# A change to a kernel

A Trainium2 kernel in raw Bass. Each change is traced through the code before it is run; then its result is given, and at the end why.

## The inputs

From the reference program:

~~~python
D_MODEL = 1024
BATCH = 1
SEQ = 256
DEPTH = 2
CHUNK = 64
EPS = 1e-6
GM_WIDTH = 1024
GM_GROUPS = 4
GM_BLOCK = 128
MLA_HEADS = 8
MLA_NOPE = 128
MLA_ROPE = 64
MLA_VDIM = 128
MLA_QK_DIM = MLA_NOPE + MLA_ROPE
MLA_Q_RANK = 384
MLA_KV_RANK = 256
MLA_WIDTH = MLA_HEADS * MLA_VDIM
ROPE_THETA = 10000.0
Q_BLOCK = 128
LRU_WIDTH = 1280
LRU_BLOCKS = 16
LRU_BW = LRU_WIDTH // LRU_BLOCKS
LRU_C = 8.0
CONV_W = 4
IN_SIZES = (GM_WIDTH, GM_WIDTH, GM_WIDTH, MLA_Q_RANK, MLA_KV_RANK, MLA_ROPE, MLA_WIDTH,
            LRU_WIDTH, LRU_WIDTH, D_MODEL, D_MODEL, D_MODEL)
N_IN = sum(IN_SIZES)
N_A = DEPTH // 2
N_B = DEPTH - N_A
POOL_WINDOWS = (2, 4, 8, 16)
POOL_GROUP = D_MODEL // len(POOL_WINDOWS)
N_HEADS = 16
HEAD_DIM = 64
N_KV_GROUPS = 4
HEADS_PER_GROUP = N_HEADS // N_KV_GROUPS
CMP_STRIDE = 16
CMP_LEN = 2 * CMP_STRIDE
CMP_HIDDEN = 128
SLC_BLOCK = 64
N_SELECT = 16
WINDOW = 512
Q_BLOCK_2 = 64
N_BRANCH = 3
ROPE_THETA_2 = 500000.0
ROT_DIM = HEAD_DIM // 4
D_FF = 2816
def setup_inputs(seed=0):
    out = dict(first_inputs(seed))
    for name, value in second_inputs(seed + 1).items():
        if name != "x":
            out[name + "_2"] = value
    return out
def setup_inputs(seed=0):
    import zlib
    import numpy as np
    out = dict(_drawn_inputs(seed))
    spreads = {}
    factors = {'gm_ln_g': 4.464,
     'gm_ln_b': 4.127,
     'gm_bs': 3.979,
     'mla_q_norm_g': 8.0,
     'mla_kv_norm_g': 8.0,
     'lru_b_a': 42.332,
     'lru_b_x': 24.612,
     'norm_kv_2': 8.0,
     'cmp_pos_k_2': 8.0,
     'cmp_pos_v_2': 4.129,
     'ffn_conv_b_2': 4.882,
     'norm_ple_2': 8.0}
    for name, (base, spread) in spreads.items():
        noise = np.random.default_rng([zlib.crc32(name.encode()), seed]).standard_normal(out[name].shape)
        drawn = base * np.exp(spread * noise) if base else spread * noise
        out[name] = __import__('jax').numpy.asarray(drawn.astype(out[name].dtype))
    for name, factor in factors.items():
        out[name] = (out[name] * factor).astype(out[name].dtype)
    return out
~~~

## The kernel

This version passes the check below. Parts that the changes do not touch are left out, as marked.

~~~python
import math
from collections import defaultdict
from contextlib import ExitStack
import numpy as np
import concourse.bass as bass
from concourse import mybir
F32 = mybir.dt.float32
F32R = mybir.dt.float32r
I32 = mybir.dt.int32
ACT = mybir.ActivationFunctionType
ALU = mybir.AluOpType
AX = mybir.AxisListType
P = 128
D = 1024
TOK = 256
TT = TOK // P
KT = D // P
# ... lines 18 to 24 left out
LT = LRU // P
# ... lines 26 to 38 left out
SW = 256
PIECE = 1024
RING = 6
# ... lines 42 to 47 left out
ROW2 = {}
_at = 2 * P
for _name, _n in (("mix", L * KT), ("kv", KT), ("ffn", L * KT), ("ple", L * KT), ("posk", 16), ("posv", 16)):
    ROW2[_name] = _at
# ... lines 52 to 79 left out
SLOTS = STEPS = weight_slots()
PROJ_C = [(0, 2), (2, 4), (6, 4)]
DOWN = [(0, 2)] + [(2 + 4 * n, 4) for n in range(5)]
def landed(piece):
    return 16 * sum(2 if SLOTS[p // 2] == (3, 2 * QKD) else 1 for p in range(piece % RING, piece + 1, RING))
def halves(k):
    return (0, (k + 1) // 2), ((k + 1) // 2, k)
# ... lines 87 to 140 left out
ROW = {}
# ... lines 142 to 159 left out
    def value(self, key, more=0):
        return self.n[key] + more
# ... lines 162 to 164 left out
    def taken(self, key, k=1):
        self.n[key] += k
        return self.n[key]
    def bank(self, ring, j=0):
        return (self.n[ring] + j) % 4 + (0 if ring == "J" else 4)
    def turn(self, ring, j=0):
        return (self.n[ring] + j) // 4 + 1
    def go(self, key, k):
        self.n[key] += k
def program(nc, slots, ins, out):
    ctx = ExitStack()
    with ctx:
        def sb(name, shape, dt=F32):
            return ctx.enter_context(nc.sbuf_tensor(name, shape, dt))
# ... lines 179 to 189 left out
        par = sb("par", [P, 7 * P])
        x = sb("x", [P, TT, D])
        h_hi = sb("h_hi", [P, KT, TOK], F32R)
        h_lo = sb("h_lo", [P, KT, TOK], F32R)
        m = sb("m", [P, KT, TOK])
        w_hi = [sb(f"w_hi{b}", [P, PIECE], F32R) for b in range(RING)]
        landing = overlay([(f"raw{b}", [P, PIECE], F32) for b in range(RING)])
        raw = [landing[f"raw{b}"] for b in range(RING)]
        w_lo = [sb(f"w_lo{b}", [P, PIECE], F32R) for b in range(RING)]
        diag = sb("diag", [P, TT, P])
        st = sb("st", [P, 10])
        cell = sb("cell", [P, 1])
        sink = sb("sink", [P, 1])
        hf = sb("hf", [P, 2, TOK])
        decay = sb("decay", [P, L, LT])
        dt1 = sb("dt1", [P, 4, L, LT])
        sm = sb("sm", [P, 4, 16])
        ln = sb("ln", [P, 8])
# ... lines 208 to 243 left out
        ps = [ctx.enter_context(nc.psum_tensor(f"bank{b}", [P, 512], F32)) for b in range(8)]
        sems = {n: ctx.enter_context(nc.semaphore(n)) for n in (
            [f"raw_full{b}" for b in range(RING)] + ["hi_done", "w_split", "w_begun"]
            + [f"full{b}" for b in range(8)] + [f"free{b}" for b in range(8)]
            + ["const_in", "const_first", "x_in0", "x_in1", "post_in", "final_in", "rows_zero", "rows_in", "rows_first", "par_ready", "x_part", "sq_part",
               "sq_bias", "root", "inverse", "diag_ready",  "mean_sq",
               "h_hi_done", "h_ready", "act_part", "dve_step", "act_step", "conv_ready", "cq_raw", "cq_f", "c_hi_done",
# ... lines 251 to 258 left out
        full, free = ([sems[f"{k}{b}"] for b in range(8)] for k in ("full", "free"))
        c = {k: cst[:, a:b] for k, (a, b) in CONST.items()}
        R, I, cqv, c_hi, c_lo, wg = o["R"], o["I"], o["cqv"], o["c_hi"], o["c_lo"], o["wg"]
# ... lines 262 to 270 left out
        QUARTERS = [(n, t) for n in range(2) for t in range(TT)]
        TOKEN_MAJOR = [(n, t) for t in range(TT) for n in range(2)]
        p_in, pf, p_hi, p_lo, pool_a, pt = (o[k] for k in ("p_in", "pf", "p_hi", "p_lo", "pool_a", "pt"))
        y2_hi, y2_lo, ua, ug, sg = (o[k] for k in ("y2_hi", "y2_lo", "ua", "ug", "sg"))
        cos2, sin2, vsw, gt, kcz, vcz = (o[k] for k in ("cos2", "sin2", "vsw", "gt", "kcz", "vcz"))
        q2, kr2, kz, w1, cc, w2, ge, kcd, ang, posi = (o[k] for k in (
            "q2", "kr2", "kz", "w1", "cc", "w2", "ge", "kcd", "ang", "posi"))
        T1, T0, Tc, t1T, t0T, tcT, TcP = (o[k] for k in ("T1", "T0", "Tc", "t1T", "t0T", "tcT", "TcP"))
        nm, sums, rg, cm, pb, om, otmp, rtmp = (o[k] for k in ("nm", "sums", "rg", "cm", "pb", "om", "otmp", "rtmp"))
# ... lines 280 to 340 left out
                def wide_square(label, t, c0):
                    for n in range(2):
                        for k in range(2):
                            load(k, rows_of(t, l, k * 4 * P, 4, c0 + n * 512, 512))
                        w.go("S", 2)
# ... lines 346 to 368 left out
            def ffn(l):
                for i in range(FT // 2):
                    for j in range(2):
                        load(j, rows_of(up, l, 0, KT, i * SW + j * FF, SW))
                    w.go("S", 2)
                for n in range(2):
                    for j, (k, tiles) in enumerate(DOWN):
                        load(j, rows_of(dn, l, k * P, tiles, n * 512, 512))
                    w.go("S", 6)
                for n in range(2):
                    for k in range(2):
                        load(k, rows_of(ins["ple_gate_2"], l, k * 4 * P, 4, n * 512, 512))
                    w.go("S", 2)
# ... lines 382 to 469 left out
            pool.wait_ge(sems["sq_part"], 4 + 8 * L)
# ... lines 471 to 474 left out
                .then_inc(sems["nsa_in"], 16)
            for n, (a, b) in enumerate((("cmp_w1_k_2", "cmp_w2_k_2"), ("cmp_w1_v_2", "cmp_w2_v_2"))):
                pool.dma_start(w1[:, n, :, :], ins[a].rearrange("(k p) n -> p k n", p=P)).then_inc(sems["nsa_in"], 16)
                for half in range(2 - n):
                    pool.dma_start(w2[:, n, half * 64:half * 64 + 64], ins[b]).then_inc(sems["nsa_in"], 16)
            pool.wait_ge(sems["sq_part"], 4 + 8 * L + 12)
            pool.memset(kz[:, :, :, :, :], 0.0).then_inc(sems["nsa_zero"], w.given("nsa_zero"))
            pool.wait_ge(sems["sq_part"], 4 + 8 * L + 16)
            pool.dma_start(final_b[:, :], ins["norm_final_2"].partition_broadcast(P)).then_inc(sems["final_in"], 16)
        @block.tensor
        def _(pe):
            w = Walk(pe, "pe")
            def half_ready(slot, half):
                piece, b, _ = piece_of(slot, half)
                pe.wait_ge(sems["w_split"], piece + 1)
                return b
            def begun(mm):
                mm.then_inc(sems["w_begun"], w.given("w_begun"))
            def three(out_, lh, ll, rh, rl, start, stop, begins=False):
                first = pe.matmul(out_, lh, rh, start=start, stop=False)
                if begins:
                    begun(first)
                pe.matmul(out_, lh, rl, start=False, stop=False)
                return pe.matmul(out_, ll, rh, start=False, stop=stop)
# ... lines 499 to 523 left out
            def queries(j, job):
                slot = w.n["S"] + j
                for half, n in ((0, 2), (1, 1)):
                    banks = [w.bank("J", job + 2 * half + t) for t in range(n)]
                    for t, bank in enumerate(banks):
                        pe.wait_ge(free[bank], w.turn("J", job + 2 * half + t))
# ... lines 530 to 537 left out
            def tokens(j, job, act, k0=0, start=True, stop=True, ready=None, tiles=KT, only=(0, 1)):
                slot = w.n["S"] + j
                k_tiles, n = SLOTS[slot]
                banks = [w.bank("J", job + t) for t in range(TT)]
                if start and 0 in only:
                    for t, bank in enumerate(banks):
                        pe.wait_ge(free[bank], w.turn("J", job + t))
                for half in only:
                    ka, kb = halves(k_tiles)[half]
                    b = half_ready(slot, half)
                    for k in range(ka, kb):
                        if ready:
                            pe.wait_ge(sems[ready], w.value(ready, k0 + k + 1 - tiles))
                        for t in range(TT):
                            hi, lo = (a[:, k0 + k, t * P:(t + 1) * P] for a in act)
                            cols = slice((k - ka) * n, (k - ka + 1) * n)
                            mm = three(ps[banks[t]][:, 0:n], hi, lo, w_hi[b][:, cols], w_lo[b][:, cols],
# ... lines 555 to 564 stand in the diff
                b = w.bank("K", j)
                pe.wait_ge(free[b], w.turn("K", j))
                return b
            def filled(ins, b):
                ins.then_inc(sems[f"full{b}"], 1)
                w.go("K", 1)
# ... lines 571 to 612 left out
            for l in range(L):
# ... lines 614 to 721 left out
                def half_wide(act):
                    for k in range(2):
                        tokens(k, 0, act, k0=4 * k, start=k == 0, stop=k == 1)
                    w.go("S", 2), w.go("J", 2)
# ... lines 726 to 762 left out
# ... lines 763 to 769 stand in the diff
                bs_ = [half_ready(w.n["S"], half) for half in range(2)]
                for u, (n, t) in enumerate(QUARTERS):
                    bank = w.bank("J", u)
                    pe.wait_ge(free[bank], w.turn("J", u))
                    for k in range(2):
                        hi, lo = (a[:, 2 * l + k, t * P:(t + 1) * P] for a in (p_hi, p_lo))
                        cols = slice(n * 512, (n + 1) * 512)
# ... lines 777 to 782 left out
            def pooled(g):
# ... lines 784 to 786 left out
                for t in range(TT):
                    for k in range(2):
                        pe.wait_ge(sems["h_ready"], w.value("h_ready", 2 * g + k + 1 - KT))
                        cols = slice((2 * (g % 2) + k) * SW, (2 * (g % 2) + k + 1) * SW)
                        tok = slice(t * P, (t + 1) * P)
                        mm = three(ps[bank][:, t * SW:(t + 1) * SW], h_hi[:, 2 * g + k, tok], h_lo[:, 2 * g + k, tok],
                                   w_hi[b][:, cols], w_lo[b][:, cols], k == 0, k == 1, g % 2 == 0 and t == 0 and k == 0)
                mm.then_inc(sems[f"full{bank}"], 1)
            for g in range(4):
# ... lines 796 to 802 stand in the diff
# ... lines 803 to 811 left out
            def ffn(l):
                if l:
                    ple_product(1)
                turn_x()
                for i in range(FT // 2):
                    features(0, 0, TWO, h, ready="h_ready")
                    features(1, 2, TWO, h)
# ... lines 819 to 831 stand in the diff
                assert w.n["K"] == k0 + NSA_AT[name], name
                return side()
# ... lines 834 to 843 left out
            def emptied(name):
                if name in LATE_SCORES:
                    b = w.bank("J", LATE_SCORES[name])
                    pe.wait_ge(free[b], w.turn("J", LATE_SCORES[name]) + 1)
# ... lines 848 to 861 stand in the diff
                features(j, 2 * j, TWO, h, ready=None if j else "h_ready")
            pe.wait_ge(sems["cc_ready"], w.taken("cc_ready"))
            b = job("hidden")
# ... lines 865 to 942 left out
            def combine2(g):
                b = score_job(f"C{g}")
                pe.wait_ge(sems["o_ready"], 2 * g + 2)
                for u in range(2):
                    pe.matmul(ps[b][:, u * TOK:(u + 1) * TOK], vcz[:, g, u * P:(u + 1) * P], tcT[:, g, :],
                              start=True, stop=False)
                    for qt in range(TT):
# ... lines 950 to 969 stand in the diff
            for t in range(TT):
                mm = pe.transpose(ps[b][:, 48 * t:48 * t + 48], gtT[0:48, t * P:(t + 1) * P], c["ident"][0:48, 0:48])
# ... lines 972 to 1014 left out
# ... lines 1015 to 1024 stand in the diff
        def _(act):
            w = Walk(act, "act")
            def hi(j, half, ahead=2):
                slot = w.n["S"] + j + ahead
                if slot < len(SLOTS):
                    piece, b, size = piece_of(slot, half)
                    act.wait_ge(sems[f"raw_full{b}"], landed(piece))
                    act.copy(w_hi[b][:, 0:size], raw[b][:, 0:size]).then_inc(sems["hi_done"], 1)
# ... lines 1033 to 1043 left out
            def square(n, t, src):
                act.activation(G_t[:, t, n * 512:(n + 1) * 512], src, ACT.Square,
                               accum_out=st[:, 2 * t + n:2 * t + n + 1]).then_inc(sems["sq_part"], w.given("sq_part"))
# ... lines 1047 to 1050 left out
            def square_bank(n, t, u):
                act.wait_ge(free[w.bank("J", u)], w.turn("J", u) + 1)
                square_x(n, t)
# ... lines 1054 to 1059 stand in the diff
                act.activation(st[:, 6 + t:7 + t], st[:, 2 * t + 1:2 * t + 2], ACT.Sqrt, bias=st[:, 4 + t:5 + t],
                               scale=1.0 / D).then_inc(sems["root"], w.given("root"))
            def split_h(gain, keep=False):
                for k in range(KT):
# ... lines 1064 to 1066 left out
                    else:
                        act.wait_ge(sems["h_ready"], w.value("h_ready", k - 3))
# ... lines 1069 to 1071 left out
                if keep:
                    act.wait_ge(sems["h_ready"], w.value("h_ready"))
# ... lines 1074 to 1076 left out
                    for k in range(4):
                        act.wait_ge(free[w.bank("K", k)], w.turn("K", k) + 1)
                w.go("K", KT // 2)
            act.wait_ge(sems["const_first"], 16)
            act.copy(sink[:, :], c["ident"][:, 0:1])
            for t in range(TT):
                act.wait_ge(sems[f"x_in{t}"], 16)
                for n in range(2):
                    square_x(n, t)
# ... lines 1086 to 1091 left out
            def root_yc(i, tile0):
                t = dyn(i, 1, tile0)
                act.wait_ge(sems["sqrt_ask"], w.taken("sqrt_ask"))
                act.activation(R[:, t, :], R[:, t, :], ACT.Sqrt).then_inc(sems["sqrt_done"], w.given("sqrt_done"))
            def high_yc(i, tile0):
                t = dyn(i, 1, tile0)
                act.wait_ge(sems["yc_f"], w.taken("yc_f"))
                act.copy(yc_hi[:, t, :], R[:, t, :]).then_inc(sems["yc_hi_done"], w.given("yc_hi_done"))
# ... lines 1100 to 1105 stand in the diff
                        act.wait_ge(sems["decay_part"], w.taken("decay_part"))
                        act.activation(dt1[:, 1, :, :], dt1[:, 0, :, :], ACT.Exp)\
# ... lines 1108 to 1118 left out
                for j, nt in enumerate((2, 1, 2)):
                    for n in range(2):
                        hi(j, n)
                    for n in range(nt):
                        b = w.bank("J", job)
                        act.wait_ge(full[b], w.turn("J", job))
                        act.activation(m[:, job, :], acc(b), ACT.Square).then_inc(sems["cq_raw"], w.given("cq_raw"))
# ... lines 1126 to 1269 left out
                gate("gc", None)
# ... lines 1271 to 1276 stand in the diff
                w.go("J", 4)
                evacuated_all()
                for n in range(2):
                    if n == 0:
                        high_merged(1)
                        if l == L - 1:
                            for j in range(L):
                                act.wait_ge(sems["pf_ready"], w.taken("pf_ready"))
                                for f in range(2):
# ... lines 1286 to 1321 stand in the diff
                            hi(s, n)
                            if s == n == 0:
                                act.wait_ge(sems["f_ready"], w.taken("f_ready", 2))
                            first_of("J", 2 * s + n, dst[:, n, :], ACT.Identity,
                                     bias=col(i * 2 + (conv_row(l, 3) + c0 + n)),
# ... lines 1327 to 1331 left out
                    for n in range(2):
                        act.wait_ge(sems["f_f"], w.taken("f_f"))
# ... lines 1334 to 1365 stand in the diff
                for t in tiles:
                    act.activation(h2_hi[:, t, :], m[:, t, :], ACT.Identity, scale=col(ROW2["mix"] + KT + t))\
# ... lines 1368 to 1432 left out
            def high_o(g):
# ... lines 1434 to 1436 left out
                act.copy(h_hi[:, 2 * g:2 * g + 2, :].rearrange("p a n -> p (a n)"), ps[b][:, :])\
                    .then_inc(sems["o_hi_done"], w.given("o_hi_done"))
            for i in range(3):
                query(i)
            act.activation(sink[:, :], c["eps"], ACT.Exp)
            exps2(0)
            exps2(1)
            query(3)
            turned2(0)
# ... lines 1446 to 1448 left out
            act.activation(Tc[:, :, :, :], Tc[:, :, :, :], ACT.Exp).then_inc(sems["tc_exp"], 1)
# ... lines 1450 to 1452 left out
                evac("K", at(f"ct{i}"), tcT[:, 2 * i:2 * i + 2, :].rearrange("p a n -> p (a n)"), width=512)
# ... lines 1454 to 1459 stand in the diff
            high_o(2)
# ... lines 1461 to 1470 stand in the diff
        @block.vector
        def _(dve):
            w = Walk(dve, "dve")
            def lo(j, half, ahead=2):
                slot = w.n["S"] + j + ahead
                if slot < len(SLOTS):
                    piece, b, size = piece_of(slot, half)
# ... lines 1478 to 1485 stand in the diff
                dve.wait_ge(sems["root"], w.taken("root"))
                dve.reciprocal(st[:, 8 + t:9 + t], st[:, 6 + t:7 + t]).then_inc(sems["inverse"], w.given("inverse"))
                dve.wait_ge(sems["inverse"], w.value("inverse"))
            def diagonal(t):
                inverse(t)
                dve.tensor_scalar(diag[:, t, :], c["ident"], st[:, 8 + t:9 + t], None, ALU.mult)\
                    .then_inc(sems["diag_ready"], w.given("diag_ready"))
            def biases(order=QUARTERS):
# ... lines 1494 to 1502 stand in the diff
                    dve.wait_ge(sems["h_hi_done"], w.taken("h_hi_done"))
                    dve.scalar_tensor_tensor(h_lo[:, k, :], ps[b][:, (k // 4) * TOK:(k // 4 + 1) * TOK], gain(k),
                                             h_hi[:, k, :].bitcast(F32), ALU.mult, ALU.subtract)\
                        .then_inc(sems["h_ready"], w.given("h_ready"))
                if not keep:
                    dve.wait_ge(sems["h_ready"], w.value("h_ready"))
                    for k in range(4):
                        dve.sem_inc(free[w.bank("K", k)], 1)
                w.go("K", KT // 2)
            def add_x_bank(n, t, u):
                b = w.bank("J", u)
                dve.wait_ge(full[b], w.turn("J", u))
                dve.tensor_tensor(x[:, t, n * 512:(n + 1) * 512], x[:, t, n * 512:(n + 1) * 512], ps[b][:, :], ALU.add)\
                    .then_inc(free[b], 1)
            def dyn(i, k, n):
                return bass.ds(i * k + n, 1)
            def rows_turned(u, r, n):
                b = w.bank("K", u)
                dve.wait_ge(full[b], w.turn("K", u))
# ... lines 1522 to 1528 stand in the diff
            low_h(lambda k: vec(0, "pre", k))
# ... lines 1530 to 1574 left out
            def finish(t):
                dve.wait_ge(sems["sqrt_done"], w.taken("sqrt_done"))
                dve.scalar_tensor_tensor(R[:, t, :], R[:, t, :], 2.0, rec[:, :, :], ALU.mult, ALU.mult)\
                    .then_inc(sems["dve_step"], w.given("dve_step"))
                dve.wait_ge(sems["dve_step"], w.value("dve_step"))
                dve.tensor_tensor(xc[:, t, :], R[:, t, :], xc[:, t, :], ALU.mult)
                dve.tensor_scalar(I[:, t, :], rec[:, :, :], 2.0, -1.0, ALU.mult, ALU.add)\
                    .then_inc(sems["dve_step"], w.given("dve_step"))
                dve.wait_ge(sems["dve_step"], w.value("dve_step"))
                dve.tensor_tensor_scan(R[:, t, :].rearrange("p a n -> p (a n)"),
                                            I[:, t, :].rearrange("p a n -> p (a n)"),
                                            xc[:, t, :].rearrange("p a n -> p (a n)"), 0.0, ALU.mult, ALU.add)\
                                                .then_inc(sems["dve_step"], w.given("dve_step"))
                dve.wait_ge(sems["dve_step"], w.value("dve_step"))
                dve.tensor_tensor(R[:, t, :], R[:, t, :], zc[:, t, :], ALU.mult)\
                    .then_inc(sems["yc_f"], w.given("yc_f"))
# ... lines 1591 to 1593 left out
                    .then_inc(sems["yc_ready"], w.given("yc_ready"))
# ... lines 1595 to 1600 stand in the diff
                            rows_turned(u, 1 + 2 * u, 2)
# ... lines 1602 to 1863 left out
                if l == L - 1:
# ... lines 1865 to 1872 left out
                    for n in range(L):
                        dve.wait_ge(sems["p_hi_done"], w.taken("p_hi_done"))
# ... lines 1875 to 1883 stand in the diff
                    b = w.bank("J", 2 * n + t)
                    dve.wait_ge(free[b], w.turn("J", 2 * n + t) + 1)
                    cols = slice(n * 512, (n + 1) * 512)
                    dve.scalar_tensor_tensor(x[:, t, cols], y_t[:, t, cols], st[:, 8 + t:9 + t], x[:, t, cols],
                                             ALU.mult, ALU.add).then_inc(sems["x_part"], w.given("x_part"))
# ... lines 1889 to 1891 left out
# ... lines 1892 to 1925 stand in the diff
                b = w.bank("J", g)
                dve.wait_ge(full[b], w.turn("J", g))
                dve.tensor_tensor(pt[:, :, g * SW:(g + 1) * SW], ps[b][:, :].rearrange("p (t n) -> p t n", t=TT),
# ... lines 1929 to 1945 stand in the diff
# ... lines 1946 to 1961 left out
                    for n in range(2):
                        dve.wait_ge(sems["f_hi_done"], w.taken("f_hi_done"))
                        t = dyn(i, 2, n)
                        dve.tensor_tensor(y2_lo[:, t, :], ua[:, n:n + 1, :], y2_hi[:, t, :].bitcast(F32),
# ... lines 1966 to 1988 stand in the diff
                        dve.tensor_tensor(m_t[:, t, cols], G_t[:, t, cols], m_t[:, t, cols], ALU.mult)\
                            .then_inc(sems["dve_step"], w.given("dve_step"))
# ... lines 1991 to 2012 stand in the diff
# ... lines 2013 to 2149 left out
                    dve.tensor_copy(dst, ps[b][:, :]).then_inc(free[w.bank("K", at(f"X{g}.{n}"))], 1)
# ... lines 2151 to 2172 left out
                dve.sem_inc(sems["o_split"], 1)
# ... lines 2174 to 2221 left out
            weigh2(3)
# ... lines 2223 to 2243 stand in the diff
    import concourse.bacc as _bacc
# ... lines 2245 to 2248 left out
    for name in INPUTS:
        a = _np.ascontiguousarray(inputs[name])
        arrays[f"in_{name}"] = a
        ins[name] = nc.dram_tensor(f"in_{name}", a.shape, _mybir.dt.from_np(a.dtype), kind="ExternalInput").ap()
    a = shape_constants()
    arrays["in_shape_constants"] = a
    ins["shape_constants"] = nc.dram_tensor("in_shape_constants", a.shape, _mybir.dt.float32, kind="ExternalInput").ap()
# ... lines 2256 to 2259 left out
~~~

## The check

Each version is built for the chip and then run in the instruction-level simulator with its race detector on. The run must end, and the outputs must be finite and agree with the reference within bounds. A version can fail by a data race, a semaphore race, a deadlock, NaN or inf, wrong values, a read of memory that it has not written, or a refusal by the build. The simulator fills memory that was never written with NaN and refuses most reads of bytes that still belong to an earlier tile.

## Change 1, to the kernel above

~~~diff
--- before.py
+++ after.py
@@ -555,10 +555,31 @@
                                        start and k == 0, stop and k == k_tiles - 1, k == ka and t == 0)
                             if stop and k == k_tiles - 1:
                                 mm.then_inc(sems[f"full{banks[t]}"], 1)
-            def wide_square(label, act, ready=None):
+            def tokens_in_turn(parts, job, act):
+                for t in range(TT):
+                    bank = w.bank("J", job + t)
+                    if parts[0][1] == 0:
+                        pe.wait_ge(free[bank], w.turn("J", job + t))
+                    for j, k0 in parts:
+                        slot = w.n["S"] + j
+                        k_tiles, n = SLOTS[slot]
+                        for half, (ka, kb) in enumerate(halves(k_tiles)):
+                            b = half_ready(slot, half)
+                            first_piece = (j, half) == (parts[0][0], 0)
+                            for k in range(ka, kb):
+                                hi, lo = (a[:, k0 + k, t * P:(t + 1) * P] for a in act)
+                                cols = slice((k - ka) * n, (k - ka + 1) * n)
+                                mm = three(ps[bank][:, 0:n], hi, lo, w_hi[b][:, cols], w_lo[b][:, cols],
+                                           k0 + k == 0, (j, k) == (parts[-1][0], k_tiles - 1),
+                                           k == ka and first_piece == (t == 0))
+                    mm.then_inc(sems[f"full{bank}"], 1)
+            def wide_square(label, act, ready=None, in_turn=False):
                 for n in range(2):
-                    for k in range(2):
-                        tokens(k, 2 * n, act, k0=4 * k, start=k == 0, stop=k == 1, ready=None if n else ready)
+                    if n and in_turn:
+                        tokens_in_turn([(0, 0), (1, 4)], 2, act)
+                    else:
+                        for k in range(2):
+                            tokens(k, 2 * n, act, k0=4 * k, start=k == 0, stop=k == 1, ready=None if n else ready)
                     w.go("S", 2)
                 w.go("J", 4)
             def side(j=0):
@@ -763,7 +784,8 @@
                 tokens(0, 0, h, stop=False, ready="m_ready", only=(1,))
                 tokens(1, 0, h, k0=4, start=False, ready="m_ready")
                 w.go("S", 2), w.go("J", 2)
-                half_wide(h)
+                tokens_in_turn([(0, 0), (1, 4)], 0, h)
+                w.go("S", 2), w.go("J", 2)
             w.go("f_ready", 2)
             def ple_product(l):
                 pe.wait_ge(sems["p_ready2"], l + 1)
@@ -796,7 +818,7 @@
                 pooled(g)
             w.go("S", 1), w.go("J", 4)
             pe.wait_ge(sems["pool_in"], 32)
-            for u, (n, t) in enumerate(QUARTERS):
+            for u, (n, t) in enumerate(TOKEN_MAJOR):
                 if t == 0:
                     for g in (2 * n, 2 * n + 1):
                         pe.wait_ge(free[w.bank("J", g)], w.turn("J", g))
@@ -819,13 +841,24 @@
                     w.go("S", 2), w.go("J", 4)
                 w.go("f_ready", FT)
                 for n in range(2):
-                    for j, (k, tiles) in enumerate(DOWN):
+                    for j, (k, tiles) in enumerate(DOWN[:4] if n else DOWN):
                         tokens(j, 2 * n, (y2_hi, y2_lo), k0=k, start=j == 0, stop=j == 5,
                                ready=None if n else "f_ready", tiles=FT)
+                    if n:
+                        tokens_in_turn([(4, DOWN[4][0]), (5, DOWN[5][0])], 2, (y2_hi, y2_lo))
                     w.go("S", 6)
                 w.go("J", 4)
+                if l == 0:
+                    pe.wait_ge(sems["nsa_in"], 96)
+                    filled(constant_term(side(), 1), w.bank("K"))
                 turn_x()
-                wide_square("ple", h, "h_ready")
+                wide_square("ple", h, "h_ready", in_turn=True)
+            def constant_term(b, n):
+                for k in range(16):
+                    mm = pe.matmul(ps[b][:, n:1 + n], w1[:, n, k, :],
+                                   par[:, ROW2["posv" if n else "posk"] + k:ROW2["posv" if n else "posk"] + k + 1],
+                                   start=(k == 0), stop=(k == 15))
+                return mm
             ffn(0)
             k0 = w.n["K"]
             def job(name):
@@ -848,14 +881,8 @@
                     return
                 n = k0 + NSA_AT[name]
                 pe.wait_ge(free[n % 4 + 4], n // 4 + 2)
-            pe.wait_ge(sems["nsa_in"], 96)
             b = job("bias")
-            for n in range(2):
-                for k in range(16):
-                    mm = pe.matmul(ps[b][:, n:1 + n], w1[:, n, k, :],
-                                   par[:, ROW2["posv" if n else "posk"] + k:ROW2["posv" if n else "posk"] + k + 1],
-                                   start=(k == 0), stop=(k == 15))
-            filled(mm, b)
+            filled(constant_term(b, 0), b)
             assert w.n["K"] == k0 + NSA_AT["norm0"]
             turn_x()
             for j in range(4):
@@ -950,20 +977,23 @@
                         mm = pe.matmul(ps[b][:, u * TOK + qt * P:u * TOK + (qt + 1) * P],
                                        om[:, g % 2, qt, u * P:(u + 1) * P], c["ident"], start=False, stop=qt == 1)
                 scored(f"C{g}", mm, b)
-            def project2(g):
-                pe.wait_ge(sems["o_split"], g + 1)
-                for half in range(2):
-                    k = 2 * g + half
-                    b = half_ready(w.n["S"] + g, half)
-                    for u, (n, t) in enumerate(QUARTERS):
-                        bank = w.bank("J", u)
-                        if k == 0:
-                            pe.wait_ge(free[bank], w.turn("J", u))
-                        cols = slice(n * 512, (n + 1) * 512)
-                        mm = three(ps[bank][:, :], h_hi[:, k, t * P:(t + 1) * P], h_lo[:, k, t * P:(t + 1) * P],
-                                   w_hi[b][:, cols], w_lo[b][:, cols], k == 0, k == KT - 1, u == 0)
-                        if k == KT - 1:
-                            mm.then_inc(sems[f"full{bank}"], 1)
+            def project2(groups, order, turn=None):
+                for g in groups:
+                    pe.wait_ge(sems["o_split"], g + 1)
+                    for half in range(2):
+                        k = 2 * g + half
+                        b = half_ready(w.n["S"] + g, half)
+                        for at, (n, t) in enumerate(order):
+                            u = QUARTERS.index((n, t))
+                            bank = w.bank("J", u)
+                            if k == 0:
+                                pe.wait_ge(free[bank], w.turn("J", u))
+                            begins = at == 0 and (turn is None or (k == 2 * groups[0]) == (turn == 0))
+                            cols = slice(n * 512, (n + 1) * 512)
+                            mm = three(ps[bank][:, :], h_hi[:, k, t * P:(t + 1) * P], h_lo[:, k, t * P:(t + 1) * P],
+                                       w_hi[b][:, cols], w_lo[b][:, cols], k == 0, k == KT - 1, begins)
+                            if k == KT - 1:
+                                mm.then_inc(sems[f"full{bank}"], 1)
             query(0)
             b = job("gates")
             pe.wait_ge(free[gate_job % 4], gate_job // 4 + 2)
@@ -1015,10 +1045,11 @@
             combine2(2)
             values2(3)
             w.go("J", 13)
-            project2(0)
+            project2([0], QUARTERS)
             combine2(3)
-            for g in (1, 2, 3):
-                project2(g)
+            project2([1], QUARTERS)
+            for t in range(TT):
+                project2([2, 3], [(0, t), (1, t)], t)
             w.go("S", 4), w.go("J", 4)
             ffn(1)
         @block.scalar
@@ -1054,6 +1085,8 @@
             def square_part(n, t):
                 act.wait_ge(sems["x_part"], w.taken("x_part"))
                 square_x(n, t)
+            def preload(func):
+                act.activation(sink[:, :], c["eps"], func)
             def root(t):
                 act.wait_ge(sems["sq_part"], w.value("sq_part"))
                 act.wait_ge(sems["sq_bias"], w.taken("sq_bias"))
@@ -1100,6 +1133,7 @@
             for l in range(L):
                 if l:
                     split_h(lambda k: vec(l, "pre", k))
+                    hi(-1, 0), hi(-1, 1)
                 for i in range(5):
                     if l == 0 and i == 1:
                         w.go("K", 3)
@@ -1271,6 +1305,7 @@
                 for n in range(2):
                     for j in range(3):
                         if n == 1 and j == 2:
+                            preload(ACT.Sqrt)
                             high_merged(0)
                         hi(j, 0), hi(j, 1)
                     w.go("S", 3)
@@ -1286,36 +1321,41 @@
                                     ins_ = act.copy(p_hi[:, 2 * j + f, :], pf[:, 2 * j + f, :])
                                 ins_.then_inc(sems["p_hi_done"], w.given("p_hi_done"))
                             w.go("K", 2)
-                    hi(0, 0), hi(0, 1), hi(1, 0), hi(1, 1)
+                    hi(0, 0), hi(0, 1)
+                    if n == 0:
+                        hi(1, 0), hi(1, 1)
                     for t in range(TT):
                         b = w.bank("J", 2 * n + t)
                         act.wait_ge(full[b], w.turn("J", 2 * n + t))
                         square(n, t, ps[b][:, :])
                         if n:
                             root(t)
+                            square_part(0, t)
+                            square_part(1, t)
                     w.go("S", 2)
                 w.go("J", 4)
-                for n, t in TOKEN_MAJOR:
-                    square_part(n, t)
             def col(r, n=1):
                 return par[:, bass.ds(r, n)]
             def ple_product():
                 for u, (n, t) in enumerate(QUARTERS):
                     evac("J", u, m_t[:, t, n * 512:(n + 1) * 512], width=512)
                 w.go("S", 1), w.go("J", 4)
-            hi(0, 0), hi(0, 1)
+            hi(-1, 0), hi(-1, 1)
             ple_product()
             split_h(lambda k: col(ROW2["mix"] + k))
+            hi(-1, 0), hi(-1, 1)
             hi(0, 0), hi(0, 1)
             w.go("S", 1), w.go("J", 4)
-            for u, (n, t) in enumerate(QUARTERS):
+            for u, (n, t) in enumerate(TOKEN_MAJOR):
                 square_bank(n, t, u)
             w.go("J", 4)
             def ffn(l):
                 if l:
-                    hi(0, 0), hi(0, 1)
+                    hi(-1, 0), hi(-1, 1)
                     ple_product()
                 split_h(lambda k: col(ROW2["ffn"] + l * KT + k))
+                if l:
+                    hi(-1, 0), hi(-1, 1)
                 for i in range(FT // 2):
                     for s, (dst, c0) in enumerate(((ua, 0), (ug, FT))):
                         for n in range(2):
@@ -1334,32 +1374,41 @@
                         act.copy(y2_hi[:, dyn(i, 2, n), :], ua[:, n:n + 1, :])\
                             .then_inc(sems["f_hi_done"], w.given("f_hi_done"))
                     w.go("S", 2), w.go("J", 4)
+                preload(ACT.Sqrt)
                 for n in range(2):
-                    for j in range(6):
+                    for j in range(5 if n else 6):
                         hi(j, 0), hi(j, 1)
                     for t in range(TT):
                         square_bank(n, t, 2 * n + t)
                     w.go("S", 6)
                 w.go("J", 4)
+                if l == 0:
+                    w.go("K", 1)
                 split_h(lambda k: col(ROW2["ple"] + l * KT + k))
+                hi(-1, 0), hi(-1, 1)
                 for n in range(2):
                     hi(0, 0), hi(0, 1)
                     if n:
                         for t in range(TT):
                             square_part(0, t)
-                    hi(1, 0), hi(1, 1)
+                    else:
+                        hi(1, 0), hi(1, 1)
                     for t in range(TT):
                         evac("J", 2 * n + t, G_t[:, t, n * 512:(n + 1) * 512], ACT.Sigmoid, width=512)
+                        if n:
+                            preload(ACT.Sqrt)
+                            square_part(1, t)
+                        if n and t == 0:
+                            preload(ACT.Sigmoid)
                     w.go("S", 2)
                 w.go("J", 4)
-                for t in range(TT):
-                    square_part(1, t)
             ffn(0)
             k0 = w.n["K"]
             def at(name):
                 return NSA_AT[name] - (w.n["K"] - k0)
             w.go("K", 1)
             split_h(lambda k: col(ROW2["kv"] + k), keep=True)
+            hi(-1, 0), hi(-1, 1)
             act.copy(ident_r[:, :], c["ident"])
             act.copy(causal_r[:, :], c["causal1"][:, P:TOK]).then_inc(sems["masks_r"], 1)
             def split_h2(tiles):
@@ -1454,6 +1503,7 @@
             turned2(1)
             high_o(0)
             exps2(3)
+            preload(ACT.Sqrt)
             high_o(1)
             turned2(2)
             turned2(3)
@@ -1461,10 +1511,10 @@
             w.go("J", 13)
             hi(0, 0), hi(0, 1)
             high_o(3)
-            for j in (1, 2, 3):
+            for j in (1, 2):
                 hi(j, 0), hi(j, 1)
-            for u, (n, t) in enumerate(QUARTERS):
-                square_bank(n, t, u)
+            for n, t in TOKEN_MAJOR:
+                square_bank(n, t, 2 * n + t)
             w.go("S", 4), w.go("J", 4)
             w.go("K", len(NSA_JOBS) - 5)
             ffn(1)
@@ -1478,8 +1528,8 @@
                     dve.wait_ge(sems["hi_done"], piece + 1)
                     dve.tensor_tensor(w_lo[b][:, 0:size], raw[b][:, 0:size], w_hi[b][:, 0:size].bitcast(F32),
                                       ALU.subtract).then_inc(sems["w_split"], 1)
-            def bias(t, order=QUARTERS):
-                dve.wait_ge(sems["sq_part"], w.value("sq_part", order.index((0, t)) + 1))
+            def bias(t, order=QUARTERS, at=None):
+                dve.wait_ge(sems["sq_part"], w.value("sq_part", at or order.index((0, t)) + 1))
                 dve.tensor_scalar(st[:, 4 + t:5 + t], st[:, 2 * t:2 * t + 1], 1.0 / D, EPS, ALU.mult, ALU.add)\
                     .then_inc(sems["sq_bias"], w.given("sq_bias"))
             def inverse(t):
@@ -1494,9 +1544,6 @@
                 for t in range(TT):
                     bias(t, order)
                 w.go("sq_part", 4)
-            def diagonals():
-                for t in range(TT):
-                    diagonal(t)
             def low_h(gain, keep=False):
                 for k in range(KT):
                     b = w.bank("K", k % 4)
@@ -1522,7 +1569,7 @@
                 dve.tensor_copy(par[:, r * P:(r + n) * P], ps[b][:, 0:n * P]).then_inc(free[b], 1)
                 dve.wait_ge(free[b], w.turn("K", u) + 1)
             biases(TOKEN_MAJOR)
-            diagonals()
+            diagonal(0), diagonal(1)
             rows_turned(0, 0, 1)
             w.go("K", 1)
             lo(0, 0, ahead=0)
@@ -1595,6 +1642,7 @@
             for l in range(L):
                 if l:
                     low_h(lambda k: vec(l, "pre", k))
+                    lo(-1, 0), lo(-1, 1)
                 for i in range(5):
                     if l == 0 and i == 1:
                         for u in range(3):
@@ -1875,9 +1923,9 @@
                         dve.tensor_tensor(p_lo[:, 2 * n:2 * n + 2, :], pf[:, 2 * n:2 * n + 2, :],
                                           p_hi[:, 2 * n:2 * n + 2, :].bitcast(F32), ALU.subtract)\
                             .then_inc(sems["p_ready2"], w.given("p_ready2"))
-                def scaled(n, t):
+                def scaled(n, t, at):
                     b = w.bank("J", 2 * n + t)
-                    dve.wait_ge(sems["sq_part"], w.value("sq_part", 2 * n + t + 1))
+                    dve.wait_ge(sems["sq_part"], w.value("sq_part", at))
                     dve.tensor_tensor(y_t[:, t, n * 512:(n + 1) * 512], ps[b][:, :], post_b[:, n * 512:(n + 1) * 512],
                                       ALU.mult).then_inc(free[b], 1)
                 def add_y(n, t):
@@ -1892,34 +1940,27 @@
                 for k in range(2):
                     lo(k, 0), lo(k, 1)
                 for t in range(TT):
-                    scaled(0, t)
+                    scaled(0, t, t + 1)
                 for t in range(TT):
                     bias(t)
-                for k in (2, 3):
-                    lo(k, 0), lo(k, 1)
-                scaled(1, 0)
-                inverse(0)
-                add_y(0, 0)
-                add_y(1, 0)
-                scaled(1, 1)
-                w.go("sq_part", 4)
-                bias(0, TOKEN_MAJOR)
-                inverse(1)
-                add_y(0, 1)
-                diagonal(0)
-                add_y(1, 1)
-                bias(1, TOKEN_MAJOR)
-                w.go("sq_part", 4)
-                diagonal(1)
+                lo(2, 0), lo(2, 1)
+                for t in range(TT):
+                    scaled(1, t, 3 + 3 * t)
+                    inverse(t)
+                    add_y(0, t)
+                    add_y(1, t)
+                    bias(t, at=4 + 3 * t)
+                    diagonal(t)
+                w.go("sq_part", 8)
                 w.go("S", 4), w.go("J", 4)
             def col(r, n=1):
                 return par[:, bass.ds(r, n)]
             def flat(t):
                 return t.rearrange("p a n -> p (a n)")
-            lo(0, 0), lo(0, 1)
+            lo(-1, 0), lo(-1, 1)
             w.go("S", 1), w.go("J", 4)
             low_h(lambda k: col(ROW2["mix"] + k))
-            lo(0, 0), lo(0, 1)
+            lo(-1, 0), lo(-1, 1)
             w.go("S", 1)
             dve.wait_ge(sems["pool_in"], 32)
             for g in range(4):
@@ -1929,17 +1970,24 @@
                                   scale_b[:, g * SW:(g + 1) * SW].unsqueeze(1).to_broadcast([P, TT, SW]), ALU.mult)\
                     .then_inc(free[b], 1)
             w.go("J", 4)
-            for u, (n, t) in enumerate(QUARTERS):
-                if u == 2:
-                    biases()
-                add_x_bank(n, t, u)
+            lo(-1, 0), lo(-1, 1)
+            add_x_bank(0, 0, 0)
+            add_x_bank(1, 0, 1)
+            bias(0, TOKEN_MAJOR)
+            add_x_bank(0, 1, 2)
+            diagonal(0)
+            add_x_bank(1, 1, 3)
+            bias(1, TOKEN_MAJOR)
+            diagonal(1)
+            w.go("sq_part", 4)
             w.go("J", 4)
-            diagonals()
-            def ffn(l):
+            def ffn(l, finish):
                 if l:
-                    lo(0, 0), lo(0, 1)
+                    lo(-1, 0), lo(-1, 1)
                     w.go("S", 1), w.go("J", 4)
                 low_h(lambda k: col(ROW2["ffn"] + l * KT + k))
+                if l:
+                    lo(-1, 0), lo(-1, 1)
                 for i in range(FT // 2):
                     for s, (u_, c0) in enumerate(((ua, 0), (ug, FT))):
                         for n in range(2):
@@ -1966,23 +2014,26 @@
                                                  ALU.subtract).then_inc(sems["f_ready"], w.given("f_ready"))
                     w.go("S", 2), w.go("J", 4)
                 for n in range(2):
-                    for j in range(5):
+                    for j in range(5 if n else 6):
                         lo(j, 0), lo(j, 1)
                     if n:
                         biases()
                     for t in range(TT):
                         add_x_bank(n, t, 2 * n + t)
-                    if n:
-                        diagonals()
-                    lo(5, 0), lo(5, 1)
+                        if n:
+                            diagonal(t)
                     w.go("S", 6)
                 w.go("J", 4)
+                if l == 0:
+                    constant_term(1)
                 low_h(lambda k: col(ROW2["ple"] + l * KT + k))
+                lo(-1, 0), lo(-1, 1)
                 for n in range(2):
-                    for k in range(2):
-                        lo(k, 0), lo(k, 1)
+                    lo(0, 0), lo(0, 1)
                     if n:
                         biases()
+                    else:
+                        lo(1, 0), lo(1, 1)
                     for t in range(TT):
                         cols = slice(n * 512, (n + 1) * 512)
                         dve.wait_ge(free[w.bank("J", 2 * n + t)], w.turn("J", 2 * n + t) + 1)
@@ -1991,22 +2042,26 @@
                         dve.wait_ge(sems["dve_step"], w.value("dve_step"))
                         dve.tensor_tensor(x[:, t, cols], x[:, t, cols], m_t[:, t, cols], ALU.add)\
                             .then_inc(sems["x_part"], w.given("x_part"))
+                        if n:
+                            finish(t)
                     w.go("S", 2)
                 w.go("J", 4)
-            ffn(0)
+            def constant_term(n):
+                b = w.bank("K")
+                dve.wait_ge(full[b], w.turn("K"))
+                dve.tensor_copy(pb[:, n:n + 1], ps[b][:, n:n + 1]).then_inc(free[b], 1)
+                dve.wait_ge(free[b], w.turn("K") + 1)
+                w.go("K", 1)
+            ffn(0, diagonal)
             def at(name):
                 return NSA_AT[name] - (w.n["K"] - nsa0)
             nsa0 = w.n["K"]
             def settle(ins_):
                 ins_.then_inc(sems["dve_step"], w.given("dve_step"))
                 dve.wait_ge(sems["dve_step"], w.value("dve_step"))
-            b = w.bank("K", at("bias"))
-            dve.wait_ge(full[b], w.turn("K", at("bias")))
-            dve.tensor_copy(pb[:, :], ps[b][:, 0:2]).then_inc(free[w.bank("K", at("bias"))], 1)
-            dve.wait_ge(free[w.bank("K", at("bias"))], w.turn("K", at("bias")) + 1)
-            w.go("K", 1)
-            diagonals()
+            constant_term(0)
             low_h(lambda k: col(ROW2["kv"] + k), keep=True)
+            lo(-1, 0), lo(-1, 1)
             dve.wait_ge(sems["nsa_in"], 96)
             dve.tensor_copy(ang[:, 0, :], posi[:, :]).then_inc(sems["dve_step"], w.given("dve_step"))
             dve.wait_ge(sems["dve_step"], w.value("dve_step"))
@@ -2223,21 +2278,22 @@
             w.go("J", 13)
             lo(0, 0), lo(0, 1)
             low_o(3)
-            for j in (1, 2, 3):
+            for j in (1, 2):
                 lo(j, 0), lo(j, 1)
-            for u, (n, t) in enumerate(QUARTERS):
-                if u == 2:
-                    biases()
-                add_x_bank(n, t, u)
-            diagonals()
+            for t in range(TT):
+                add_x_bank(0, t, t)
+                add_x_bank(1, t, 2 + t)
+                bias(t, TOKEN_MAJOR)
+                diagonal(t)
+            w.go("sq_part", 4)
             w.go("S", 4), w.go("J", 4)
             w.go("K", len(NSA_JOBS) - 5)
-            ffn(1)
-            dve.wait_ge(sems["final_in"], 16)
-            for t in range(TT):
+            def final(t):
+                dve.wait_ge(sems["final_in"], 16)
                 inverse(t)
                 dve.scalar_tensor_tensor(m_t[:, t, :], x[:, t, :], st[:, 8 + t:9 + t], final_b[:, :], ALU.mult, ALU.mult)\
                     .then_inc(sems["out_ready"], 1)
+            ffn(1, final)
 INPUTS = ['x', 'pre_norm_g', 'w_in', 'gm_ln_g', 'gm_ln_b', 'gm_ws', 'gm_bs', 'mla_q_norm_g', 'mla_w_uq', 'mla_kv_norm_g', 'mla_w_ukv', 'lru_conv_w', 'lru_conv_b', 'lru_w_a', 'lru_b_a', 'lru_w_x', 'lru_b_x', 'lru_lambda', 'w_proj_a', 'w_proj_b', 'w_proj_c', 'w_out', 'post_norm_g', 'p_2', 'positions_2', 'norm_mix_2', 'pool_w_2', 'pool_scale_2', 'norm_kv_2', 'w_kv_2', 'cmp_pos_k_2', 'cmp_w1_k_2', 'cmp_w2_k_2', 'cmp_pos_v_2', 'cmp_w1_v_2', 'cmp_w2_v_2', 'w_in_b_2', 'w_out_b_2', 'norm_ffn_2', 'ffn_up_2', 'ffn_conv_2', 'ffn_conv_b_2', 'ffn_down_2', 'norm_ple_2', 'ple_gate_2', 'ple_proj_2', 'norm_final_2']
 def kernel(**inputs):
     import numpy as _np
~~~

### Trace

**1. Hunks in order.**
- PE: `tokens_in_turn` runs all pieces for t=0, then for t=1. It is used in the last `wide_square` pass, the second half of w_out, and DOWN slots 4 and 5.
- PE: the quarters after pooling go in `TOKEN_MAJOR`.
- PE: `constant_term(side(), 1)` moves into ffn(0) on one K bank. `project2` takes groups, order and turn.
- ACT: `preload` writes `sink`. `hi(-1)` replaces the last `hi(1)` of several passes.
- ACT: in the w_out pass, `square_part(0, t)` and `square_part(1, t)` move inside the t loop, right after `root(t)`.
- DVE: `lo` is re-placed in the same way, `bias` gains `at`, and `diagonals` is dropped.
- DVE: the w_out pass becomes one loop over t. `ffn` takes `finish`. `constant_term` writes one column of `pb`.

**2. Do pieces in `tokens_in_turn` begin once each and in order?** Parts [(0,0),(1,4)] hold pieces a, b, c, d. `first_piece == (t == 0)` is true for a at t=0. At t=1 it is true for b, c and d. Each piece counts once, and b counts after the last use of a. The t=1 bank needs nothing from t=0's evacuation. For the DOWN tail, `parts[0][1]` is DOWN[4][0] = 14, so no free wait is issued; slot 0 issued it through `tokens(... start)`. The start flag `k0 + k == 0` never fires there and the stop flag fires at the last k of slot 5. Correct.

**3. Do hi and lo visit the same slots?** In the w_out pass with base S, ACT does S+2 and S+3 (n=0), then S+4 (n=1). After S becomes S+4, `hi(-1)` is slot S+5. DVE does `lo(0)`, `lo(1)`, `lo(2)` = S+2, S+3, S+4, then `lo(-1)` = S+5. For the ple_product slot B, ACT does B+1, then (base B+1) B+2 and B+3. DVE does B+1, then (base B+2) `lo(-1)` twice. The first of those two stands before pooling, so the walk has to be recounted.

**4. Correction to that count.** DVE's first `lo(-1)` at base B is B+1. Then comes `w.go("S", 1)` and `lo(-1)` at base B+1, which is B+2. After another go, `lo(-1)` at B+2 gives B+3. This equals ACT's list, and ffn(0) then starts at base+2 on both engines. DOWN: ACT does 6 then 5, and DVE `5 if n else 6` does the same, with `hi(-1)`/`lo(-1)` after the ple split. These agree.

**5. K walk for the moved constant.** PE evaluates `side()` and then `w.bank("K")` before `filled` advances K, so the bank is the same. ACT does `w.go("K", 1)` for l == 0 and DVE's `constant_term` advances by 1. `k0` and `nsa0` are read after ffn(0), so names stay relative. `nsa_in` reaches 6·16 = 96 from loads gated on `sq_part` 4+8L, which has already passed. PE writes column 1 and DVE reads column 1; the later job does column 0. Whether `pb` overlays a buffer live in ffn(0) stands in lines left out.

**6. Where is `root` called for the x squares?** The body of `square_x` is left out. The passing code fixes the order, however. Its DVE ran `diagonal(0)`, whose `inverse(0)` waits on `root`, before `add_y(1, 1)`. ACT's `square_part(1, 1)` waits for that add's `x_part`. So the root for x token 0 must be issued before `square_part(1, 1)`, that is, with `square_part(1, 0)`, whose printed body is only the wait and `square_x`. Hence `square_x(1, t)` ends in `root(t)`.

**7. w_out pass, `sq_part` by hand (relative).** ACT order is now: y(0,0)=1, y(0,1)=2, y(1,0)=3, root(0), x(0,0)=4, x(1,0)=5, root'(0), y(1,1)=6, root(1), x(0,1)=7, x(1,1)=8, root'(1). DVE waits 1 and 2 for `scaled(0, t)` and `bias(t)`, 3 and 6 for `scaled(1, t)`, 4 and 7 for the second bias. All of these match, and `w.go("sq_part", 8)` is right.

**8. The same pass, `sq_bias` by hand.** Does each root wait for its own bias? DVE gives in this order: bias(0)=1, bias(1)=2 (the loop `for t in range(TT): bias(t)` ahead of the main loop), bias'(0)=3 inside t=0, bias'(1)=4 inside t=1. ACT takes in this order, through `act.wait_ge(sems["sq_bias"], w.taken("sq_bias"))`: root(0)=1, root'(0)=2, root(1)=3, root'(1)=4. Root'(0) needs bias'(0), which is 3, yet it waits only for 2. The first bias(1) already met that. Formerly root(0) and root(1) took 1 and 2 before the x roots took 3 and 4.

**9. Does anything else order bias'(0) before root'(0)?** Root'(0) reads `bias=st[:, 4 + t:5 + t]`, that is st[:, 4]. Bias'(0) writes st[:, 4] on DVE. Root'(0) also waits for ACT's own `sq_part` at 5. That depends on `x_part` from `add_y(1, 0)`, which DVE issues before bias'(0). Bias'(0) waits for `sq_part` 4, an edge from ACT to DVE, the wrong direction. `diagonal(0)` comes later and waits on ACT. No edge from the write to the read exists. The engines run independently, so only timing places the tiny DVE op ahead of the 512-wide square. The same happens for both l.

**10. Other root pairings.** In the mix pass bias(0) precedes root(0) and bias(1) precedes root(1), counts 1 and 2. Down and ple issue `biases()` before the n=1 additions. The attention residual gives bias(t) after `add_x_bank(1, t, 2 + t)`, while root(t) waits t+1. `diagonal(t)` follows that bias, so no cycle forms. These close.

**11. `project2` turns.** For turn 0, k=4 begins; for turn 1, k=5, 6, 7 begin. `QUARTERS.index` keeps banks 2n+t as ACT and DVE use them. `finish` is `diagonal` or `final`, both defined before their call. `preload` writes `sink` on ACT only.

**12. Weighing.** The count in step 8 disagrees on every schedule. The simulated value may well be right, since bias'(0) is short, but the write and the read of st[:, 4] are unordered. The deadlock suspicions closed. A data race is the forecast, found in the first layer's w_out pass.

Verdict before the run: it fails with a data race (chance of passing: 7 in 100).

### Result

The version failed with a data race.

~~~text
RaceCondition: Single-core race (core 0)
READ(st) without proper synchronization with prior op WRITE(st) which is DVE instruction #441, but this READ is only synchronized with DVE instructions through #440.
Prior Instruction I-15051 : DVE TensorScalarPtr wait:S[sq_part]>=8 out=[dt.float32@st_set+4:[[10, 128], [1, 1]]] in=[dt.float32@st_set:[[10, 128], [1, 1]], 0.0009765625, 0.000001] op0=AluOpType.mult reverse0=False op1=AluOpType.add reverse1=False apply_transpose=False is_tensor_scalar_addr=False is_scalar_tensor_tensor=False is_tensor_tensor_scan=False negate_second_output=False  update:S[sq_bias]++1
Current Instruction I-12230 : ACT Activation wait:S[sq_bias]>=4 out=[dt.float32@st_set+6:[[10, 128], [1, 1]]] in=[dt.float32@st_set+1:[[10, 128], [1, 1]], dt.float32@st_set+4:[[10, 128], [1, 1]], 0.0009765625, 0] func=ActivationFunctionType.Sqrt  update:S[root]++1
~~~

## Trying a fix

Steps 8 and 9 found this fault: write #441 is bias'(0), the fifth sq_bias increment from the start; the ACT root'(0) waits for 4, which bias(1), #440, supplies. One repair is to give increments in the order root takes them: each y bias inside its own token's turn.

~~~diff
--- before.py
+++ after.py
@@ -1942,8 +1942,7 @@
                 for t in range(TT):
                     scaled(0, t, t + 1)
+                lo(2, 0), lo(2, 1)
                 for t in range(TT):
                     bias(t)
-                lo(2, 0), lo(2, 1)
-                for t in range(TT):
                     scaled(1, t, 3 + 3 * t)
                     inverse(t)
~~~

DVE now gives bias(0), bias'(0), bias(1), bias'(1), matching the four roots on ACT. Bias(1) still reads st[:, 2] before add_y(0, 1) lets its square overwrite it, and root(1) waits for it after diagonal(0) is fed, so no cycle forms. The other printed root pairings agree. The risk left is a fault hidden by the first, such as the overlay of pb or a left-out line. Chance of passing: 83 in 100.

The patched version failed with a data race.

~~~text
RaceCondition: Single-core race (core 0)
WRITE(sink) without proper synchronization with prior op WRITE(sink) which is Activation instruction #910, but this WRITE is only synchronized with Activation instructions through #908.
Prior Instruction I-13377 : ACT Activation out=[dt.float32@sink_set:[[1, 128], [1, 1]]] in=[dt.float32@cst_set+128:[[1733, 128], [1, 1]], 0, 1, 0] func=ActivationFunctionType.Sigmoid 
Current Instruction I-13380 : ACT Activation out=[dt.float32@sink_set:[[1, 128], [1, 1]]] in=[dt.float32@cst_set+128:[[1733, 128], [1, 1]], 0, 1, 0] func=ActivationFunctionType.Sqrt 
~~~

### A second try, on top of the first

The message no longer names st: the first fault is gone, and another it hid now shows. In the n=1 ple pass, ACT issues preload(Sqrt), the square and root(0), then preload(Sigmoid), which is #910. For t=1 follow evac and preload(Sqrt), which writes sink again. The last wait covering ACT's own work is likely the sq_part wait in root(0), hence #908, so the two preloads are unordered. The added `preload(ACT.Sigmoid)` set this off. One repair is a completion wait between them. The evac after #910 raises free of its bank to turn + 1, the count DVE already waits for; ACT can wait for it ahead of the Sqrt preload, which keeps both preloads. Other printed preloads have roots or a long chain of waits between them.

~~~diff
--- before.py
+++ after.py
@@ -1397,4 +1397,5 @@
                         evac("J", 2 * n + t, G_t[:, t, n * 512:(n + 1) * 512], ACT.Sigmoid, width=512)
                         if n:
+                            act.wait_ge(free[w.bank("J", 2 * n + t)], w.turn("J", 2 * n + t) + 1)
                             preload(ACT.Sqrt)
                             square_part(1, t)
~~~

The wait on free observes the evac issued after preload(Sigmoid), so the second Sqrt write follows #910. Only that evac supplies the count, and it waits for nothing later on ACT, so no cycle appears; the next increment of the bank comes after this wait. The evac body is left out, but DVE waits for the same value. The remaining risk is the preload before high_o(1), whose chain is partly unseen, and other hidden faults. Chance of passing: 80 in 100.

The patched version passed the check.

The run confirms both patches together; no run tested the added wait alone, and the patched version was not run on a chip. The added wait orders the two writes of `sink`, but it orders more than needed: at t=0 it is superfluous, and both Sqrt preloads of this pass now wait for the `evac` before them to complete. No printed line reads `sink`, so as far as the printed code shows the order of these writes changes no output. The evac body and the chain before `high_o(1)` were guesses. In the first try, "bias(1), #440, supplies" is false in its number: `bias(1)` gives the count 4, but #440 is the instruction directly before the write, in `add_y(1, 0)`, which reaches ACT through `x_part`.

## Why change 1 failed

`root` takes the next count through `w.taken("sq_bias")`, so the DVE gives must stand in the order of the ACT takes. Before the change both roots of y took their counts ahead of the roots of x, as DVE gave them.

The second fault follows another rule: outside TensorE, an engine's own program order does not count in the check as completion between two writes of the same bytes. Between the Sigmoid preload and the next Sqrt preload, the printed lines show no wait for an ACT instruction at or after the first. Before the change neither `preload` stood there.

The Trainium skill's architecture page says engines run in parallel, joined only by semaphores, and calls unsynced access a real hazard. A chip could therefore take the root of a stale `st[:, 4]`; whether the timing would show it is not run.

The trace in hindsight. The forecast was right about the first failure. Step 8 decided it, and step 9 rightly found no other edge. Step 11 noted that `preload` writes `sink` on ACT only and stopped there; being on one engine did not settle it, and the first patched run showed the second fault.

Step 3 is false in "then (base B+2) `lo(-1)` twice". The three `lo(-1)` calls stand at bases B, B+1 and B+2, giving B+1, B+2 and B+3; step 4 corrected it.

Step 6 inferred the root's place from DVE's order, because the lines after `square` are left out; the message's ACT read supports it. Step 5 rests partly on a left-out `nsa_in` load and left the `pb` overlay open. The first result does not settle that overlay; the patched version keeps those lines and passed.

To carry over. When one counted semaphore stands for several writes and the order of its gives or takes is changed, list gives and takes side by side. A wait can be met by another write's increment while the needed write is still to come. Check scratch bytes written twice by one engine other than TensorE as well: the second write needs a wait or an explicit drain that covers the first.
